# Two-layer modulated encoder trunk with attention, Fourier mixing and feed-forward

A Trainium2 kernel in Tile, and a series of changes to it. Each change is traced through the code, then its result is given.

The kernel runs two encoder layers over 768 tokens, six row tiles of 128, as a list of `Step` objects that `run` emits one after another. Most matrix products use a three-term split: each fp32 operand becomes a rounded `hi` and a residue `lo`, and TensorE accumulates hi·hi, hi·lo and lo·hi in PSUM banks. The up projection of the feed-forward block uses seven half-size products per column pair instead of eight, from blocks that `form_step` and `up_weights` prepare on ScalarE and VectorE. Weights, residual rows and temporaries share the 21 slots of the tag `w`, and `run` loads and splits weights ahead of their steps by distances in microseconds and by `free_blocks()`, which counts live Python references. Semaphores and slot releases are generated from the recorded accesses, and slots of one tag are taken in the order in which the code first writes the tiles.

## The inputs

The reference program's inputs, by name, type and shape:

~~~text
x_prompt: float32 [1, 256, 1024]
x_sample: float32 [1, 512, 1024]
c_prompt: float32 [1, 1024]
c_sample: float32 [1, 1024]
w_ada: float32 [2, 1024, 6144]
b_ada: float32 [2, 6144]
g_mix_pre: float32 [2, 1024]
g_mix_post: float32 [2, 1024]
w_in: float32 [2, 1024, 3392]
g_q: float32 [2, 512]
w_q_b: float32 [2, 512, 1536]
g_kv: float32 [2, 256]
w_kv_b: float32 [2, 256, 2048]
w_attn_o: float32 [2, 1024, 1024]
w_four: float32 [2, 512, 1024]
w_out: float32 [2, 1024, 1024]
g_ffn_pre: float32 [2, 1024]
g_ffn_post: float32 [2, 1024]
w_up: float32 [2, 1024, 5632]
w_conv: float32 [2, 3, 5632]
b_conv: float32 [2, 5632]
w_down: float32 [2, 2816, 1024]
~~~

## The kernel

This version passes the check below. Parts that the changes do not touch are left out, as marked.

~~~python
import sys
from contextlib import ExitStack
import numpy as np
import concourse.bass as bass
import concourse.tile as tile
from concourse import mybir
from concourse.masks import make_identity
from concourse._compat import with_exitstack
F32 = mybir.dt.float32
F32R = mybir.dt.float32r
AF = mybir.ActivationFunctionType
ALU = mybir.AluOpType
AX = mybir.AxisListType
D = 1024
L = 2
NH = 8
QL = 512
DFF = 2816
NF = DFF // 128
EPS = 1e-6
SCALE = 192.0 ** -0.5
OFF_KV, OFF_F, OFF_G = 512, 832, 1344
REQ = ((0, 512), (512, 256))
NT = 6
R_BUFS = 6
D_BUFS = 18
W_BUFS = 21
DMA_SCRATCH = 4096
LA_DMA = 24.0
LA_SPLIT = 10.0
LA_MAX = 50.0
RESERVE = 4
SLACK = 4
RAWS = 4
DIRECT = 0
MM_US = 1.0 / 2400.0
HP = 50
FIXED = 43
KEEP = [0, 0, 0, 2, 3, 0]
def req_of(t):
    return 0 if t < 4 else 1
class Weight:
    def __init__(self, parts, n, split=True, perm=None):
        self.parts, self.n, self.split_, self.perm = parts, n, split, perm
        self.raw = self.hi = self.lo = self.eng = self.load = self.own_split = None
        self.raws = 1
class Step:
    def __init__(self, emit, us, weights=(), hold=0):
        self.emit, self.us, self.weights, self.hold = emit, us, list(weights), hold
@with_exitstack
def encoder_trunk(ctx, tc, a, consts, y_prompt, y_sample):
    nc = tc.nc
    cp = ctx.enter_context(tc.tile_pool(name="const", bufs=1))
    rp = ctx.enter_context(tc.tile_pool(name="rows", bufs=R_BUFS))
    dbl = ctx.enter_context(tc.tile_pool(name="doubles", bufs=D_BUFS))
    wp = ctx.enter_context(tc.tile_pool(name="blocks", bufs=W_BUFS))
    sp = ctx.enter_context(tc.tile_pool(name="small", bufs=24))
    vp = ctx.enter_context(tc.tile_pool(name="vecs", bufs=2))
    pp = ctx.enter_context(tc.tile_pool(name="acc", bufs=8, space=bass.MemoryType.PSUM))
    dp = ctx.enter_context(tc.tile_pool(name="scratch", bufs=1, space=bass.MemoryType.DRAM))
# ... lines 61 to 64 left out
    def row(dt=F32):
        return rp.tile([128, 768], dt, tag="r", name=nm("r"))
    def double(dt=F32, shape=(128, 1536)):
        return dbl.tile(list(shape), dt, tag="d", name=nm("d"))
    def pair():
        d = double(F32R)
        return d[:, 0:768], d[:, 768:1536]
    blocks = []
    def blk(dt=F32, shape=(128, 1024)):
        blocks.append(wp.tile(list(shape), dt, tag="w", name=nm("w")))
        return blocks[-1]
    def free_blocks():
        blocks[:] = [blocks[i] for i in range(len(blocks)) if sys.getrefcount(blocks[i]) > 2]
        return W_BUFS - len(blocks)
    def small(n=2):
        return sp.tile([128, n], F32, tag=f"s{n}", name=nm("s"))
    def bank():
        return pp.tile([128, 512], F32, tag="ps", name=nm("ps"))
    def f(ap):
        return ap.bitcast(F32)
    ident = cp.tile([128, 128], F32, name="ident")
    make_identity(nc, ident)
    neg_half = cp.tile([128, 1], F32, name="neg_half")
    nc.gpsimd.memset(neg_half, -0.5)
    sel = cp.tile([128, 2], F32, name="sel")
    ones = cp.tile([128, 32], F32, name="ones")
    nc.gpsimd.memset(ones, 1.0)
    c32 = cp.tile([128, 8, 32], F32, name="c32")
    nc.vector.memset(c32, 0.0)
    rope_t = cp.tile([128, 4, 64], F32, name="rope_t")
    xs = dp.tile([768, D], F32, name="xs")
    sig_d = dp.tile([8, 128, 768], F32, name="sig_d")
    mb_d = dp.tile([8, 128, 768], F32, name="mb_d")
    mod_d = {(l, seg): dp.tile([2, D], F32, name=f"mod_d_{l}_{seg}") for l in range(L) for seg in range(6)
             if l or seg > 1}
    x_in = [(a["x_sample"][0, t * 128:(t + 1) * 128, :] if t < 4 else
             a["x_prompt"][0, (t - 4) * 128:(t - 3) * 128, :]) for t in range(NT)]
    y_out = [(y_sample[0, t * 128:(t + 1) * 128, :] if t < 4 else
              y_prompt[0, (t - 4) * 128:(t - 3) * 128, :]) for t in range(NT)]
    def w_dma(w):
        if w.load:
            w.load()
            return
        w.raw = blk(F32)
        for off, n, src, shp in w.parts:
            dst = w.raw[:, off:off + n]
# ... lines 111 to 113 left out
    def w_split(w):
        if w.own_split:
            w.own_split()
            return
        if not w.split_:
            return
        w.hi = blk(F32R)
        w.lo = blk(F32R)
        for o_, i_ in w.perm or [(lambda z: z[:, 0:w.n],) * 2]:
            nc.scalar.activation(out=o_(w.hi), in_=i_(w.raw), func=AF.Copy)
            (w.eng or nc.vector).tensor_sub(out=o_(w.lo), in0=i_(w.raw), in1=f(o_(w.hi)))
        w.raw = None
    def w_rows(src2d, k0, nk, c0, n):
        s = src2d[k0 * 128:(k0 + nk) * 128, c0:c0 + n].rearrange("(k p) c -> p k c", p=128)
        return Weight([(0, nk * n, s, ("p (k c) -> p k c", dict(k=nk)))], nk * n)
    def view(w, nk):
        return tuple(z[:, 0:w.n].rearrange("p (k c) -> p k c", k=nk) for z in (w.hi, w.lo))
    def mm3(out, items, stop=True):
        n = len(items)
        for i, (lh, ll, rh, rl) in enumerate(items):
            nc.tensor.matmul(out, lh, rh, start=(i == 0), stop=False)
            nc.tensor.matmul(out, lh, rl, start=False, stop=False)
            nc.tensor.matmul(out, ll, rh, start=False, stop=(stop and i == n - 1))
    def mm3_req(outs, lhs, rhs, first=True, last=True):
        n = len(lhs)
        for k in range(n):
# ... lines 140 to 163 left out
    def load_vecs(l, eng=nc.gpsimd):
        v = vp.tile([128, 3, 128], F32, tag="v", name=nm("v"))
        def rows(src):
            return src.rearrange("(k p) -> k p", p=128)
# ... lines 168 to 213 left out
    def mod_vec(l, seg, dst, k0, n, src):
        if (dst, l, seg) not in state:
            state[dst, l, seg] = vp.tile([128, 8, 2], F32, tag=f"{dst}{seg // 3}", name=nm("m"))
# ... lines 217 to 273 left out
    def mod_cols(l, sh, sc):
# ... lines 275 to 281 left out
        def fin():
            ps = bank()
            nc.tensor.transpose(ps[:, 0:32], box.pop()[0:32, 0:128], ident[0:32, 0:32])
            for i, (dst, seg) in enumerate((("sh", sh), ("sc", sc))):
                state[dst, l, seg] = vp.tile([128, 8, 2], F32, tag=f"{dst}{seg // 3}", name=nm("m"))
# ... lines 287 to 289 left out
    def load_gt(l, seg):
        def emit():
            state["gt", l, seg] = [double()[:, 0:D], double()[:, 0:D]] if seg == 2 else [blk(F32), blk(F32)]
            for r in range(2):
                nc.gpsimd.dma_start(out=state["gt", l, seg][r], in_=mod_d[l, seg][r].partition_broadcast(128))
        return Step(emit, 0)
    def to_h(pair, xns, sc, sh, H, fold):
        r = req_of(2 * pair)
        cols = slice(pair * 256, pair * 256 + 256)
        late = []
        def flush():
# ... lines 301 to 330 left out
    def h_step(sc, sh, pair, fold=None):
        def emit():
            if pair == 0:
                state["H"] = new_h()
            with tc.high_priority(offset=HP if pair < 2 or fold is None else 0):
                to_h(pair, [state.pop(("xn", 2 * pair)), state.pop(("xn", 2 * pair + 1))], state[sc], state[sh], state["H"],
                     fold)
        return Step(emit, 1.7)
    def form_step(sc, sh, pair):
        r = req_of(2 * pair)
        def emit():
            if pair == 0:
                state["FH"] = [(double(F32R, (128, 4, 384)), double(F32R, (128, 4, 384))) for _ in range(7)]
            xns = [state.pop(("xn", 2 * pair)), state.pop(("xn", 2 * pair + 1))]
            c = slice(pair * 128, pair * 128 + 128)
            with tc.high_priority(offset=HP):
                h = [blk(F32, (128, 4, 2, 128)) for _ in range(2)]
                for i in range(4):
                    ps = bank()
# ... lines 350 to 353 left out
                    for kh in range(2):
                        k = i + 4 * kh
                        nc.scalar.activation(out=h[kh][:, i].rearrange("p j c -> p (j c)"),
                                             in_=ps[:, kh * 256:kh * 256 + 256], func=AF.Identity,
                                             scale=state[sc][:, k, r:r + 1], bias=state[sh][:, k, r:r + 1])
                r11, r12, r21, r22 = (h[kh][:, :, j, :] for kh in range(2) for j in range(2))
                t = [blk(F32, (128, 2, 4, 128)) for _ in range(2)]
                t1, t2, t3, t4 = t[0][:, 0], t[0][:, 1], t[1][:, 0], t[1][:, 1]
                def split(i, z):
                    hi, lo = (x[:, :, c] for x in state["FH"][i])
                    nc.scalar.activation(out=hi, in_=z, func=AF.Copy)
                    nc.vector.tensor_sub(out=lo, in0=z, in1=f(hi))
                split(0, r11)
                nc.vector.tensor_sub(out=t1, in0=r12, in1=r11)
                split(4, t1)
                nc.vector.tensor_sub(out=t2, in0=r22, in1=t1)
                split(1, t2)
                split(2, r21)
                nc.vector.tensor_sub(out=t3, in0=r22, in1=r12)
                split(3, t3)
                split(6, r22)
                nc.vector.tensor_sub(out=t4, in0=r21, in1=t2)
                split(5, t4)
        return Step(emit, 1.7)
    def new_h():
        return [pair() for _ in range(8)]
    def add_post(t, dst):
        def emit():
            z, r = state.pop(("z", t))
            x = state["x", t]
            m = small(2)
            for i, (zi, c0, n) in enumerate(z):
                xi = x[:, c0:c0 + n]
                nc.vector.scalar_tensor_tensor(out=xi, in0=zi, scalar=r, in1=xi, op0=ALU.mult, op1=ALU.add)
                mean_square(zi, xi, D, m[:, i:i + 1])
            state["pre", t] = (z, rstd([m[:, i:i + 1] for i in range(len(z))]), dst)
        return Step(emit, 0)
    def pre_step(t, scalar=False):
        def emit():
            z, r, dst = state.pop(("pre", t))
            x = state.pop(("x", t))
            for zi, c0, n in z:
                if scalar:
                    nc.scalar.activation(out=zi, in_=x[:, c0:c0 + n], func=AF.Copy, scale=r)
                else:
                    nc.vector.tensor_scalar_mul(out=zi, in0=x[:, c0:c0 + n], scalar1=r)
            state["xn", t] = lambda k: next(zi[:, k * 128 - c0:k * 128 - c0 + 128] for zi, c0, n in z
                                            if c0 <= k * 128 < c0 + n)
            nc.sync.dma_start(out=dst, in_=x)
        return Step(emit, 0)
    def load_x(src):
        x = blk(F32)
        nc.sync.dma_start(out=x, in_=src)
        return x
    def reverse(k):
        if k % 2 == 0:
            state["R", k // 2] = blk(F32R)
        o = (k % 2) * 512
        for z in state["H"][k]:
# ... lines 413 to 421 left out
    def u_out(U, pair, ps):
        halves = (slice(0, 512), slice(512, 1024))
        if pair == 0:
            U["u"] = blk(F32)
            for p, o in zip(ps, halves):
                nc.scalar.activation(out=U["u"][:, o], in_=p, func=AF.Copy)
            return
        U[pair] = (blk(F32R), blk(F32R))
        if pair == 2:
            for p, o in zip(ps, halves):
                split_from(p, U[2][0][:, o], U[2][1][:, o])
            return
        U[0] = (blk(F32R), blk(F32R))
        u = U.pop("u")
        e = blk(F32)
        for p, o in zip(ps, halves):
            nc.vector.tensor_add(out=e[:, o], in0=u[:, o], in1=p)
# ... lines 439 to 444 left out
    def mixer_in(l, qr, fillers, start=None, tail=None):
# ... lines 446 to 448 left out
        S = state
# ... lines 450 to 459 left out
        def tok_items(t, ws):
            items = []
            for w in ws:
                vh, vl = view(w, w.nk)
                for j in range(w.nk):
                    hi, lo = S["H"][w.k0 + j]
                    c = slice(t * 128, t * 128 + 128)
                    items.append((hi[:, c], lo[:, c], vh[:, j, :], vl[:, j, :]))
            return items
        def drop(ws):
            for w in ws:
                w.hi = w.lo = None
        uw = seg_weights(OFF_F, 512, 2)
        ucols = 24 * 512 * MM_US
        pu = {}
        def u_step(pair, i):
            def emit():
                w = uw[i]
                vh, vl = view(w, 2)
                for j in range(2):
                    for t in (2 * pair, 2 * pair + 1):
                        if i == j == 0:
                            pu[t] = bank()
                        k = 2 * i + j
                        hi, lo = u_lhs(k, t)
                        nc.tensor.matmul(pu[t], hi, vh[:, j], start=(k == 0), stop=False)
                        nc.tensor.matmul(pu[t], hi, vl[:, j], start=False, stop=False)
                        nc.tensor.matmul(pu[t], lo, vh[:, j], start=False, stop=(k == 7))
                if pair == 2:
                    drop([w])
                if i == 3:
                    u_out(S["U", l], pair, [pu.pop(2 * pair), pu.pop(2 * pair + 1)])
# ... lines 492 to 508 left out
        def dft_step(g):
            def emit():
# ... lines 511 to 518 left out
                PQ = S["PQ", l]
# ... lines 520 to 531 left out
        def ch_step(g):
            def put(o, s, e, d):
                h = s // 2
                es = row(F32)
                nc.scalar.activation(out=es[:, 0:h + 1], in_=e, func=AF.Copy)
                nc.vector.tensor_sub(out=o[:, 1:h], in0=es[:, 1:h], in1=d)
                nc.vector.tensor_add(out=o[:, h + 1:s][:, ::-1], in0=es[:, 1:h], in1=d)
                nc.vector.tensor_copy(out=o[:, 0:s:h], in_=es[:, 0:h + 1:h])
            def emit():
# ... lines 541 to 543 left out
                F = S["F", l]
# ... lines 545 to 569 left out
            def emit():
                p, q = bank(), bank()
                vh, vl = view(w, 8)
                mm3_req((p, q[:, 0:256]), [(vh[:, k, :], vl[:, k, :]) for k in range(8)], S["H"])
                drop([w])
                sg = row(F32)
                nc.scalar.activation(out=sg[:, 0:512], in_=p, func=AF.Sigmoid)
                nc.scalar.activation(out=sg[:, 512:768], in_=q[:, 0:256], func=AF.Sigmoid)
                done(sg)
# ... lines 579 to 583 left out
            def emit():
                p, q = bank(), bank()
                vh, vl = view(w, 4)
                c = slice((m % 2) * 128, (m % 2) * 128 + 128)
                mm3_req((p, q[:, 0:256]), [(vh[:, k, c], vl[:, k, c]) for k in range(4)], S["F", l])
                if m % 2:
                    drop([w])
                sg = sgb.pop(m)
                nc.vector.tensor_mul(out=sg[:, 0:512], in0=p, in1=sg[:, 0:512])
                nc.vector.tensor_mul(out=sg[:, 512:768], in0=q[:, 0:256], in1=sg[:, 512:768])
                nc.gpsimd.dma_start(out=mb_d[m], in_=sg)
                if m == 7:
                    S["F", l] = None
# ... lines 597 to 613 left out
        def ckv_step(t):
            def emit():
# ... lines 616 to 629 left out
                tmp = sp.tile([128, 4, 32], F32, tag="kr4", name=nm("kr"), bufs=2)
# ... lines 631 to 641 left out
            def emit():
                ps = bank()
                mm3(ps, tok_items(t, qw))
                if t == 5:
                    drop(qw)
                if t % 2 == 0:
                    stage_q[t // 2] = double()
                st = stage_q[t // 2][:, (t % 2) * 512:(t % 2) * 512 + 512]
                ss = small(1)
                nc.scalar.activation(out=st, in_=ps, func=AF.Square, accum_out=ss)
                r = rstd([ss], 512)
                nc.scalar.activation(out=st, in_=ps, func=AF.Copy, scale=r)
# ... lines 654 to 675 left out
            def emit():
                lat_T(stage_k, 3, [vec["g_kv"][:, 0:1], vec["g_kv"][:, 1:2], None], kall, r)
                if r == 1:
                    stage_k.clear()
                    S["ckv", l], S["kr", l] = kall[0:2], kall[2]
            return Step(emit, 1.3)
        def qT(r):
            def emit():
                lat_T(stage_q, 4, [vec["g_q"][:, b:b + 1] for b in range(4)], S["cq", l], r)
                if r == 1:
                    stage_q.clear()
# ... lines 687 to 700 left out
    def rotary_q(l):
        S = state
# ... lines 703 to 745 left out
        def qr_split(h):
            def emit():
                stk = S.pop(("stk", h))
                Q = row(F32R)
                nc.scalar.activation(out=Q, in_=stk[:, 0:768], func=AF.Copy)
                nc.vector.tensor_sub(out=Q[64:128, :], in0=stk[64:128, 0:768], in1=f(Q[64:128, :]))
                S["Qr", l][h] = Q
            return Step(emit, 0)
        return [qr_step(0), qr_step(1)], [qr_split(h) for h in range(NH)]
    def attention(l, qs, early):
        S = state
# ... lines 757 to 767 left out
            def emit():
                vh, vl = view(w, 2)
                c = slice((h % 2) * 256, (h % 2) * 256 + 128)
                p, q = bank(), bank()
                mm3_req((p, q[:, 0:256]), [(vh[:, k, c], vl[:, k, c]) for k in range(2)], S["ckv", l])
                if h % 2:
                    w.hi = w.lo = None
                hi, lo = pair()
                split_from(p, hi[:, 0:512], lo[:, 0:512])
                split_from(q[:, 0:256], hi[:, 512:768], lo[:, 512:768])
                S["K", l][h] = (hi, lo)
            return Step(emit, 6 * 768 * MM_US, [w])
        def v_step(p, i):
            w = kvw[p]
            def emit():
                vv = [z.rearrange("p (k h c) -> p k h c", k=2, h=2)[:, :, :, 128:256] for z in (w.hi, w.lo)]
                ps = bank()
                for j in range(2):
                    c = slice((2 * i + j) * 128, (2 * i + j) * 128 + 128)
                    mm3(ps[:, j * 256:(j + 1) * 256].rearrange("p (h c) -> p h c", h=2),
                        [(S["ckv", l][k][0][:, c], S["ckv", l][k][1][:, c], vv[0][:, k], vv[1][:, k]) for k in range(2)])
                V = blk(F32R)
                split_from(ps, V[:, 0:512], V[:, 512:1024])
                S["V", l][p, i] = V
# ... lines 792 to 794 left out
            def emit():
                vh, vl = view(w, 4)
                c = slice((h % 2) * 128, (h % 2) * 128 + 128)
                p, q = bank(), bank()
                mm3_req((p, q[:, 0:256]), [(vh[:, k, c], vl[:, k, c]) for k in range(4)], S["cq", l])
                if h % 2:
                    w.hi = w.lo = None
                hi, lo = pair()
                for ps, (c0, s) in ((p, REQ[0]), (q[:, 0:256], REQ[1])):
                    nc.scalar.activation(out=hi[:, c0:c0 + s], in_=ps, func=AF.Copy, scale=SCALE)
                    nc.vector.scalar_tensor_tensor(out=lo[:, c0:c0 + s], in0=ps, scalar=SCALE, in1=f(hi[:, c0:c0 + s]),
                                                   op0=ALU.mult, op1=ALU.subtract)
                S["QN", l][h] = (hi, lo)
                if h == 7:
                    S["cq", l] = None
# ... lines 810 to 812 left out
        def sc_step(u):
            h, r, i = units[u]
            c0, s = REQ[r]
            def emit():
                kh, kl = (z[:, c0:c0 + s] for z in S["K", l][h])
                qh, ql = S["QN", l][h]
                Q = S["Qr", l][h]
                m1, m2 = (z[:, c0:c0 + s] for z in S["kr", l])
                P = blk(F32, (128, 2, 512))
# ... lines 822 to 848 left out
        def tr_step(u):
            h, r, i = units[u]
            s = REQ[r][1]
            def emit():
                P = live.pop(("P", u))
                ph, pl = blk(F32R, (128, 4, 256)), blk(F32R, (128, 4, 256))
                for k2 in range(s // 256):
                    ps = bank()
                    for kk in range(2):
                        for j in range(2):
                            nc.tensor.transpose(ps[:, kk * 256 + j * 128:kk * 256 + j * 128 + 128],
                                                P[:, j, (2 * k2 + kk) * 128:(2 * k2 + kk) * 128 + 128], ident)
                    split_from(ps, ph[:, 2 * k2:2 * k2 + 2, :].rearrange("p k c -> p (k c)"),
                               pl[:, 2 * k2:2 * k2 + 2, :].rearrange("p k c -> p (k c)"))
                live["PT", u] = (ph, pl)
            return Step(emit, s // 256 * 0.45)
        def pv_step(u):
            h, r, i = units[u]
            c0, s = REQ[r]
            def emit():
# ... lines 869 to 873 left out
                for k in range(s // 128):
                    t = c0 // 128 + k
                    V = S["V", l][h // 2, t // 2]
# ... lines 877 to 880 left out
                A = S["AT", l][h]
# ... lines 882 to 890 left out
            def emit():
                t = S["AT", l][h]
                hi, lo = pair()
                nc.scalar.activation(out=hi, in_=t, func=AF.Copy)
                nc.vector.tensor_sub(out=lo, in0=t, in1=f(hi))
                S["AT", l][h] = (hi, lo)
# ... lines 897 to 934 left out
    def mixer_out(l):
        S = state
# ... lines 937 to 940 left out
        def m_step(m, ks):
            def emit():
# ... lines 943 to 969 left out
                if m == 7:
                    S["AT", l] = None
            return Step(emit, 3 * len(ks) * 768 * MM_US, [aw[m]])
        early = [[m_step(0, [0, 1, 2, 3])], [m_step(0, [4, 5])], [m_step(0, [6]), m_step(1, [0, 1, 2, 3])],
                 [m_step(1, [4, 5, 6])]]
        out += [m_step(0, [7]), m_step(1, [7])] + [m_step(m, list(range(8))) for m in range(2, 8)]
        ow = [w_rows(a["w_out"][l], k, 1, 0, 1024) for k in range(8)]
        box = {}
        def wo_step(ts, ks):
            def emit():
# ... lines 980 to 983 left out
                for k in ks:
                    for t in ts:
                        mh, ml = S["MG", l][k][req_of(t)]
                        o = t * 128 - REQ[req_of(t)][0]
                        c = slice(o, o + 128)
                        for half in range(2):
                            o = slice(half * 512, half * 512 + 512)
                            ps = box["ps", t][half]
                            nc.tensor.matmul(ps, mh[:, c], ow[k].hi[:, o], start=(k == 0), stop=False)
                            nc.tensor.matmul(ps, mh[:, c], ow[k].lo[:, o], start=False, stop=False)
                            nc.tensor.matmul(ps, ml[:, c], ow[k].hi[:, o], start=False, stop=(k == 7))
                    if ts[-1] == 5:
                        ow[k].hi = ow[k].lo = None
                if ts[-1] == 5 and ks[-1] == 7:
                    S["MG", l] = None
            return Step(emit, 6 * len(ks) * len(ts) * 512 * MM_US, [ow[k] for k in ks])
        def wo_post(t):
            def emit():
                ps = box.pop(("ps", t))
                m, jk, z = small(2), row(F32), double()[:, 0:D] if t < 2 else blk(F32)
                gt = S["gt", l, 2][req_of(t)]
                for half in range(2):
                    o = slice(half * 512, half * 512 + 512)
                    mean_square(jk[:, 0:512], ps[half], D, m[:, half:half + 1])
                    nc.vector.tensor_mul(out=z[:, o], in0=ps[half], in1=gt[:, o])
                S["x", t] = box.pop(("x", t))
                S["z", t] = ([(z, 0, 1024)], rstd([m[:, 0:1], m[:, 1:2]]))
                if t == 5:
                    S.pop(("gt", l, 2))
# ... lines 1013 to 1023 left out
        out += [po[4], po[5], ad[4], ad[5], pr[4], pr[5]]
        return early, out, h[2]
    CH = [2] * 9 + [4]
    def ffn(l, h_last, fillers, last):
        S = state
        vec = S["vec", l]
        out = []
        G = {}
# ... lines 1032 to 1053 left out
        def up_weights(j):
            A = [w_rows(a["w_up"][l], 0, 8, b * DFF + j * 128, 128) for b in range(2)]
            box = {}
            us = [Weight([], 0) for _ in range(7)]
            def load():
                for i, w in enumerate(A):
                    w_dma(w)
                    box[i] = w.raw
                    w.raw = None
            us[0].load, us[0].raws = load, 2
            for u in us[1:]:
                u.load, u.raws = lambda: None, 0
            def put(i, z):
                w = us[i].home = blk(F32R)
                us[i].hi, us[i].lo = w[:, 0:512], w[:, 512:1024]
                nc.scalar.activation(out=us[i].hi, in_=z, func=AF.Copy)
                nc.vector.tensor_sub(out=us[i].lo, in0=z, in1=f(us[i].hi))
            def l11():
                put(0, box[0][:, 0:512])
            def s1():
                z = box[2] = blk(F32)
                nc.vector.tensor_add(out=z[:, 0:512], in0=box[1][:, 0:512], in1=box[1][:, 512:1024])
                put(1, z[:, 0:512])
            def s2():
                z = box[2]
                nc.vector.tensor_sub(out=z[:, 512:1024], in0=z[:, 0:512], in1=box[0][:, 0:512])
# ... lines 1080 to 1090 left out
            def l22():
                put(6, box.pop(1)[:, 512:1024])
            for u, fn in zip(us, (l11, s1, s2, l12, s3, s4, l22)):
                u.own_split = fn
            return us
        PB = {}
        def up_pair(j, us, parts=((0, 3),)):
            C = {}
            def part(p0, p1, end):
                n = (p1 - p0) * 128
                cols = slice(p0 * 128, p1 * 128)
                B = {}
                def prod(name, u, i, start, after):
                    def emit():
                        if name not in PB:
                            PB[name] = bank()
                        ps = PB[name][:, 0:n]
                        wh, wl = (z.rearrange("p (k c) -> p k c", k=4) for z in (us[u].hi, us[u].lo))
                        xh, xl = S["FH"][i]
                        for k in range(4):
                            x, y = xh[:, k, cols], xl[:, k, cols]
                            nc.tensor.matmul(ps, wh[:, k], x, start=(start and k == 0), stop=False, skip_group_check=True)
                            nc.tensor.matmul(ps, wh[:, k], y, start=False, stop=False, skip_group_check=True)
                            nc.tensor.matmul(ps, wl[:, k], x, start=False, stop=(k == 3), skip_group_check=True)
                        if end:
                            us[u].hi = us[u].lo = us[u].home = None
                        if after:
                            after(ps)
                    return Step(emit, 12 * n * MM_US, [us[u]])
                def half(b, x):
                    if b not in C:
                        C[b] = row(F32)
                    return C[b].rearrange("p (q x c) -> p q x c", x=2, c=128)[:, p0:p1, x, :]
                def q3(z):
                    return z.rearrange("p (q c) -> p q c", c=128)
                def base(name):
                    if name not in PB:
                        w = us[0].hi
                        PB[name] = bank()
                        nc.tensor.matmul(PB[name][:, 0:384], w[:, 0:128], w[:, 0:384], start=True, stop=True)
                    return PB[name][:, 0:n]
                def p1_(ps):
# ... lines 1133 to 1148 left out
                def p4(ps):
                    nc.scalar.activation(out=half(1, 0), in_=q3(ps), func=AF.Copy)
                    if end:
                        conv(j, 1, C.pop(1))
                        finish(j)
                        if j == NF - 1:
                            S["FH"] = None
                            PB.clear()
                return [prod("a", 0, 0, True, p1_), prod("c", 1, 4, True, p5), prod("b", 2, 1, False, p6),
                        prod("a", 3, 2, False, p2), prod("d", 4, 3, False, p7), prod("b", 5, 6, False, p3),
                        prod("d", 6, 5, False, p4)]
            return [part(p0, p1, p1 == 3) for p0, p1 in parts]
        dw = {j: w_rows(a["w_down"][l], j, 1, 0, 1024) for j in range(NF)}
        lc = len(CH) - 1
        Y = {}
        def down_step(c, ts, js=None, by_half=False):
            all_js = list(range(starts[c], starts[c + 1]))
            js = all_js if js is None else js
            def emit():
                for t in ts:
                    if js[0] == all_js[0]:
                        S["yp", t] = [bank(), bank()]
                        if not last:
                            S["x", t] = load_x(xs[t * 128:(t + 1) * 128, :])
                for j, half in [(j, h) for h in range(2) for j in js] if by_half else [(j, h) for j in js for h in range(2)]:
                    gh, gl = G[j]
                    for t in ts:
                        cc = slice(t * 128, t * 128 + 128)
                        o = slice(half * 512, half * 512 + 512)
                        ps = S["yp", t][half]
                        nc.tensor.matmul(ps, gh[:, cc], dw[j].hi[:, o], start=(j == all_js[0]), stop=False)
                        nc.tensor.matmul(ps, gh[:, cc], dw[j].lo[:, o], start=False, stop=False)
                        nc.tensor.matmul(ps, gl[:, cc], dw[j].hi[:, o], start=False, stop=(j == all_js[-1]))
                for j in js if ts[-1] == 5 else []:
                    G.pop(j)
                    dw[j].hi = dw[j].lo = None
            return Step(emit, 6 * len(js) * len(ts) * 512 * MM_US, [dw[j] for j in js])
        YB = []
        dwc = [[Weight([((j - starts[c]) * 512, 512, a["w_down"][l][j * 128:(j + 1) * 128, h * 512:h * 512 + 512], None)
                        for j in range(starts[c], starts[c + 1])], 1024) for h in range(2)] for c in range(lc)]
        def down_unit(c, i):
            js = list(range(starts[c], starts[c + 1]))
            t, half = i % 6, i // 6
            dc = dwc[c][half]
            def emit():
                if c == 0:
                    if i < 3:
                        YB.append(bank())
                    if t not in Y:
                        Y[t] = blk(F32)
                ps = YB[i % 3]
                y = Y[t][:, half * 512:half * 512 + 512]
                if c:
                    nc.scalar.activation(out=ps, in_=y, func=AF.Copy)
                cc = slice(t * 128, t * 128 + 128)
                for j in js:
                    o = slice((j - js[0]) * 512, (j - js[0]) * 512 + 512)
                    gh, gl = G[j]
                    nc.tensor.matmul(ps, gh[:, cc], dc.hi[:, o], start=(c == 0 and j == js[0]), stop=False,
                                     skip_group_check=True)
                    nc.tensor.matmul(ps, gh[:, cc], dc.lo[:, o], start=False, stop=False, skip_group_check=True)
                    nc.tensor.matmul(ps, gl[:, cc], dc.hi[:, o], start=False, stop=(j == js[-1]),
                                     skip_group_check=True)
                nc.scalar.activation(out=y, in_=ps, func=AF.Copy)
                if t == 5:
                    dc.hi = dc.lo = None
                if i == 11:
                    for j in js:
                        G.pop(j)
                    if c == lc - 1:
                        YB.clear()
            return Step(emit, 3 * len(js) * 512 * MM_US, [dc])
        def down_post(t):
            def emit():
                ps, y, gt = S.pop(("yp", t)), Y.pop(t), S["gt", l, 5][req_of(t)]
                m = small(2)
                d = double()
                z = [(d[:, i * 512:(i + 1) * 512], i * 512, 512) for i in range(2)]
                jk = d[:, 1024:1536]
                for i, (_, c0, n) in enumerate(z):
                    yi = y[:, c0:c0 + n]
                    nc.vector.tensor_add(out=yi, in0=ps[i], in1=yi)
                    mean_square(jk, yi, D, m[:, i:i + 1])
                for zi, c0, n in z:
                    nc.vector.tensor_mul(out=zi, in0=y[:, c0:c0 + n], in1=gt[:, c0:c0 + n])
                S["z", t] = (z, rstd([m[:, 0:1], m[:, 1:2]]))
                if t == 5:
                    S.pop(("gt", l, 5))
            return Step(emit, 0)
        tails = {}
        def last_post(t):
            def emit():
                ps, y, gt = S.pop(("yp", t)), Y.pop(t), S["gt", l, 5][req_of(t)]
                m = small(2)
                d = double()
                z, jk = [d[:, i * 512:(i + 1) * 512] for i in range(2)], d[:, 1024:1536]
                for i in range(2):
                    o = slice(i * 512, i * 512 + 512)
                    nc.vector.tensor_add(out=y[:, o], in0=ps[i], in1=y[:, o])
                    mean_square(jk, y[:, o], D, m[:, i:i + 1])
                    nc.vector.tensor_mul(out=z[i], in0=y[:, o], in1=gt[:, o])
                tails[t] = (z, rstd([m[:, 0:1], m[:, 1:2]]))
            return Step(emit, 0)
        def last_out(t):
            def emit():
                (z, r), x = tails.pop(t), S.pop(("x", t))
                for c in range(0, D, 256):
                    o = slice(c, c + 256)
                    nc.vector.scalar_tensor_tensor(out=x[:, o], in0=z[c // 512][:, c % 512:c % 512 + 256], scalar=r,
                                                   in1=x[:, o], op0=ALU.mult, op1=ALU.add)
                    if t == NT - 1 or c % 512:
                        o = slice(c if t == NT - 1 else c - 256, c + 256)
                        nc.sync.dma_start(out=y_out[t][:, o], in_=x[:, o])
            return Step(emit, 0)
        uw = {j: up_weights(j) for j in range(NF)}
        early = up_pair(0, uw[0], ((0, 2), (2, 3)))
        out += early[0] + [h_last] + early[1] + up_pair(1, uw[1])[0]
        units = []
        for j in range(2, NF):
            st = up_pair(j, uw[j])[0]
            if j % 2 == 0 and first[j - 2] < lc:
                units = [down_unit(first[j - 2], i) for i in range(12)]
            slots = [0, 0, 0, 1, 2, 1, 1] if j % 2 == 0 else [1] * 7
            for i in range(7):
                out.append(st[i])
                for _ in range(slots[i] if units else 0):
                    out.append(units.pop(0))
                if i in (2, 6):
                    out += fillers.pop(0) if fillers else []
        assert not fillers
        ds, po = [down_step(lc, [t]) for t in range(NT)], [last_post(t) if last else down_post(t) for t in range(NT)]
        ad = [add_post(t, xs[t * 128:(t + 1) * 128, :]) for t in range(NT)]
        pr = [pre_step(t) for t in range(NT)]
# ... lines 1282 to 1284 left out
        if last:
            out.append(Step(load_xs, 0))
        j0, j1 = list(range(starts[lc], NF - 1)), [NF - 1]
        out += [load_gt(l, 5), down_step(lc, [0], j0), down_step(lc, [1], j0), down_step(lc, [0], j1), po[0]]
        if last:
            lo = [last_out(t) for t in range(NT)]
            out += [down_step(lc, [1], j1), po[1], lo[0]]
            for t in range(2, NT):
                out += [ds[t] if t < NT - 1 else down_step(lc, [t], by_half=True), po[t], lo[t - 1]]
            return out + [lo[NT - 1]]
        d45 = [down_step(lc, [4, 5], [j]) for j in range(starts[lc], NF)]
        h = [h_step(("sc", l + 1, 1), ("sh", l + 1, 0), i, i == 1) for i in range(3)]
        out += [down_step(lc, [1], j1), po[1], ad[0], ad[1], pr[0], ds[2], po[2], pr[1], ad[2], ds[3], po[3], pr[2], ad[3]]
        out += d45[0:1] + [pr[3]] + d45[1:2] + [h[0]] + d45[2:] + [po[4], po[5]]
        def tail(us):
            ws = [u.weights[0] for u in us[0]]
            for w in ws:
                w.eng = nc.gpsimd
            d45[0].weights += ws[0:2]
            d45[1].weights += ws[2:3]
            d45[2].weights += ws[3:4]
            return us[0][0:1] + [h[1]] + us[0][1:] + [ad[4], ad[5]] + us[1][0:2] + [pr[4], pr[5]] + us[1][2:4] + [h[2]] + us[2]
        return out, tail
    def run(steps, fixed):
        start, acc = [], 0.0
        for s in steps:
            start.append(acc)
            acc += s.us
        order, seen = [], set()
        for i, s in enumerate(steps):
            for w in s.weights:
                if id(w) not in seen:
                    seen.add(id(w))
                    order.append((i, w))
        nd = ns = 0
        for i, s in enumerate(steps):
            now = start[i]
            spare = 1 + int(s.us / 3)
            while ns < len(order):
                k, w = order[ns]
                due = k <= i or (k <= i + 1 or start[k] - now <= LA_SPLIT) and free_blocks() >= SLACK
                if k > i and not due and not (spare and start[k] - now <= LA_MAX and free_blocks() >= RESERVE + 2
                                              and nd > ns):
                    break
                if k > i and s.hold:
                    break
                if not due:
                    spare -= 1
                if nd == ns:
                    w_dma(w)
                    nd += 1
                w_split(w)
                ns += 1
            while nd < len(order) and (sum(w.raws for _, w in order[ns:nd]) + order[nd][1].raws
                                       <= (RAWS if not s.hold else s.hold)):
                k, w = order[nd]
                if start[k] - now > LA_MAX or (start[k] - now > LA_DMA and free_blocks() <= RESERVE):
                    break
                w_dma(w)
# ... lines 1344 to 1350 left out
    def start(uw, us, S):
# ... lines 1352 to 1354 left out
        for k in range(8):
            for i in range(2):
                parts = [(s * 512, 512, a["w_ada"][0][i * 512:(i + 1) * 512, s * D + k * 128:s * D + (k + 1) * 128].rearrange(
                    "(j p) c -> p j c", p=128), ("p (j c) -> p j c", dict(j=4))) for s in range(2)]
                ws[k, i] = Weight(parts, 1024, split=False)
        def norm(t):
            def emit():
                x = xl.pop(t)
                jk, ss = blk(F32), small(1)
                mean_square(jk, x, D, ss)
                nc.vector.tensor_scalar_mul(out=x, in0=x, scalar1=rstd([ss]))
# ... lines 1366 to 1382 left out
        def ada(k):
            def emit():
                ps = bank()
                mod_mm(ps[:, 0:256].rearrange("p (s c) -> p s c", s=2),
                       [ws[k, j // 4].raw.rearrange("p (s j c) -> p j s c", s=2, j=4)[:, j % 4] for j in range(8)])
                ws[k, 0].raw = ws[k, 1].raw = None
                m = row(F32)
                nc.scalar.activation(out=m[:, 0:256], in_=ps[:, 0:256], func=AF.Copy)
                mp[k] = m
            early = [] if k % 2 else [uw[k // 2]]
            return Step(emit, 0.9, early + [ws[k, 0], ws[k, 1]], hold=5)
        def fin(k):
            def emit():
# ... lines 1396 to 1399 left out
                for s in range(2):
                    nc.tensor.matmul(p2[:, 2 * s:2 * s + 2], m[:, s * 128:(s + 1) * 128], sel, start=True, stop=True)
                for s in range(2):
                    mod_vec(0, s, "sc" if s else "sh", k, 1, p2[:, 2 * s:2 * s + 2].rearrange("p (k r) -> p k r", r=2))
# ... lines 1404 to 1413 left out
        def grow(k):
            def emit():
                if k == 0:
                    pu.extend(bank() for _ in range(4))
                vh, vl = view(uw[k // 2], 2)
                for t in range(4):
                    hi, lo = u_lhs(k, t)
                    nc.tensor.matmul(pu[t], hi, vh[:, k % 2], start=(k == 0), stop=False)
                    nc.tensor.matmul(pu[t], hi, vl[:, k % 2], start=False, stop=False)
                    nc.tensor.matmul(pu[t], lo, vh[:, k % 2], start=False, stop=(k == 7))
                if k == 7:
                    u_out(S["U", 0], 0, pu[0:2])
                    u_out(S["U", 0], 1, pu[2:4])
                    pu.clear()
# ... lines 1428 to 1435 left out
            def emit():
                if not n:
                    return
                ps = bank()
                for _ in range(n):
                    nc.tensor.matmul(ps[0:32, 0:256], c32[:, 0, :], zeros, start=True, stop=True)
            return Step(emit, 0)
        zeros = cp.tile([128, 256], F32, name="zeros")
        nc.vector.memset(zeros, 0.0)
        K = KEEP
# ... lines 1446 to 1483 left out
def tables():
# ... lines 1485 to 1489 left out
    t["rope_fm"] = np.stack([np.tile(c.T * SCALE, (4, 1)), np.tile(s.T * SCALE, (4, 1))])
# ... lines 1491 to 1504 left out
_INS = ["x_prompt", "x_sample", "c_prompt", "c_sample", "w_ada", "b_ada", "g_mix_pre", "g_mix_post", "w_in", "g_q", "w_q_b",
        "g_kv", "w_kv_b", "w_attn_o", "w_four", "w_out", "g_ffn_pre", "g_ffn_post", "w_up", "w_conv", "b_conv", "w_down"]
_OUTS = [((1, 256, 1024), "float32"), ((1, 512, 1024), "float32")]
def kernel(**inputs):
# ... lines 1509 to 1512 left out
    for name in _INS:
        v = np.ascontiguousarray(inputs[name])
        arrays[f"in_{name}_dram"] = v
        args[name] = nc.dram_tensor(f"in_{name}_dram", v.shape, mybir.dt.from_np(v.dtype), kind="ExternalInput").ap()
    for name, v in tables().items():
        arrays[f"table_{name}_dram"] = v
        consts[name] = nc.dram_tensor(f"table_{name}_dram", v.shape, mybir.dt.from_np(v.dtype), kind="ExternalInput").ap()
    outs = [nc.dram_tensor(f"out_{i}_dram", shape, mybir.dt.from_np(np.dtype(dtype)), kind="ExternalOutput").ap()
# ... lines 1521 to 1526 left out
~~~

## The check

Each version is built for the chip and then run in the instruction-level simulator with its race detector on. The run must end, and the outputs must be finite and agree with the reference within bounds. A version can fail by a data race (a PSUM bank conflict among them), a semaphore race, a deadlock, NaN or inf, wrong values, a read of memory that it has not written, or a refusal by the build. The simulator fills memory that was never written with NaN and refuses most reads of bytes that still belong to an earlier tile. Tile gives a tile its slot at its first write; tiles of one tag take their slots in the order in which the code first writes them, while other ready work may be reordered; a deadlock over slots is found when the kernel is built.

## Change 1, to the kernel above

~~~diff
--- before.py
+++ after.py
@@ -30,7 +30,6 @@
 LA_SPLIT = 10.0
 LA_MAX = 50.0
 RESERVE = 4
-SLACK = 4
 RAWS = 4
 DIRECT = 0
 MM_US = 1.0 / 2400.0
@@ -1064,7 +1063,7 @@
             for u in us[1:]:
                 u.load, u.raws = lambda: None, 0
             def put(i, z):
-                w = us[i].home = blk(F32R)
+                w = blk(F32R)
                 us[i].hi, us[i].lo = w[:, 0:512], w[:, 512:1024]
                 nc.scalar.activation(out=us[i].hi, in_=z, func=AF.Copy)
                 nc.vector.tensor_sub(out=us[i].lo, in0=z, in1=f(us[i].hi))
@@ -1113,7 +1112,7 @@
                             nc.tensor.matmul(ps, wh[:, k], y, start=False, stop=False, skip_group_check=True)
                             nc.tensor.matmul(ps, wl[:, k], x, start=False, stop=(k == 3), skip_group_check=True)
                         if end:
-                            us[u].hi = us[u].lo = us[u].home = None
+                            us[u].hi = us[u].lo = None
                         if after:
                             after(ps)
                     return Step(emit, 12 * n * MM_US, [us[u]])
@@ -1322,7 +1321,7 @@
             spare = 1 + int(s.us / 3)
             while ns < len(order):
                 k, w = order[ns]
-                due = k <= i or (k <= i + 1 or start[k] - now <= LA_SPLIT) and free_blocks() >= SLACK
+                due = k <= i + 1 or start[k] - now <= LA_SPLIT
                 if k > i and not due and not (spare and start[k] - now <= LA_MAX and free_blocks() >= RESERVE + 2
                                               and nd > ns):
                     break
~~~

The change removes SLACK and the free_blocks() condition from due in run, and drops the home attribute that put set and prod cleared. Two things are to be checked: whether every block split early under the new due finds one of the W_BUFS slots without waiting on a later-written tile, and whether us[i].hi and us[i].lo stay valid until their last matmul without home.

Up pair 0's `(0, 2)` products take 12·256/2400 = 1.28 µs each, `h_last` 1.7, the `(2, 3)` products 0.64 and up pair 1's 1.92. Pair 2 starts 28.58 µs after the first product, beyond the 10 µs of the new `due`. The unchanged spare test, `free_blocks() >= RESERVE + 2`, decides about it.

`hi` and `lo` stay valid, since a tile's last access releases its slot. But `free_blocks` keeps a block only while something beside the list holds the tile object, and `put` now leaves only slices, so split up weights read as free. The six steps from `po[4]` and the first product split pair 1; the next two bring pair 2's `l11` and `s1`.

Live then: 14 blocks of pairs 0 and 1, pair 2's two raws, `l11` block and `box[2]`, pair 3's two raws, one `dwc` raw: 21. `h_last` can transpose the `z` tiles into banks, freeing them. The `put` of `s1` waits. The 14 end with products on `FH` columns 256:384, filled from `h` blocks written after it; the other seven have later readers.

Verdict: it deadlocks.

Result: the version deadlocked.

~~~text
DeadlockException: Deadlock detected!
Tile w_1066_6279 (needed by I-6280, InstActivation from kernel.py::1068) is waiting for a slot of tag 'w' of pool 'blocks' (bufs=21); all of that tag's slots are held by w_1015_6054, w_1017_6059, w_1018_6062, w_1019_6064, w_1020_6079, w_1021_6082, w_1030_6136, w_1031_6152, w_1032_6155, w_1033_6170, w_1034_6173, w_1041_6189, w_1047_6204, w_1051_6214, w_1055_6225, w_1056_6231, w_1057_6236, w_1060_6255, w_1061_6258, w_1062_6260, w_1065_6277.
If the tiles on a line above must be live at the same time, raise bufs= for their tag or give some of them another tag.
  line 1521, in kernel: with tile.TileContext(nc) as tc:
~~~

## Change 2, to the kernel above

~~~diff
--- before.py
+++ after.py
@@ -1064,7 +1064,7 @@
             for u in us[1:]:
                 u.load, u.raws = lambda: None, 0
             def put(i, z):
-                w = us[i].home = blk(F32R)
+                w = blk(F32R)
                 us[i].hi, us[i].lo = w[:, 0:512], w[:, 512:1024]
                 nc.scalar.activation(out=us[i].hi, in_=z, func=AF.Copy)
                 nc.vector.tensor_sub(out=us[i].lo, in0=z, in1=f(us[i].hi))
@@ -1322,7 +1322,7 @@
             spare = 1 + int(s.us / 3)
             while ns < len(order):
                 k, w = order[ns]
-                due = k <= i or (k <= i + 1 or start[k] - now <= LA_SPLIT) and free_blocks() >= SLACK
+                due = k <= i + 1 or start[k] - now <= LA_SPLIT
                 if k > i and not due and not (spare and start[k] - now <= LA_MAX and free_blocks() >= RESERVE + 2
                                               and nd > ns):
                     break
~~~

The change stores put's block in a local w instead of us[i].home, leaving prod's clearing line as it is, and makes due in run depend on step distance and LA_SPLIT alone. Two things are to be checked: whether free_blocks() still bounds the remaining lookahead safely once put returns, and whether w_split calls admitted by due leave slots for the blocks that earlier steps write.

`free_blocks` keeps an entry only while `sys.getrefcount(blocks[i]) > 2`, that is, while something beside the list and the call holds the tile object. When `put` returns, `w` is gone and `us[i].hi` and `us[i].lo` are slices. `prod`'s `us[u].home = None` only writes an unused attribute. So every split up block reads as free, and the spare branch passes `free_blocks() >= RESERVE + 2`, one split per step shorter than 3 µs, up to 50 µs ahead.

`due` alone reaches 10 µs, while up pair 2 starts 28.58 µs after the first product, so `due` does not admit it. The spare branch finishes pair 1 by the first product and takes pair 2's `l11` and `s1` at the next two.

Seven blocks each of pairs 0 and 1, pair 2's two raws, `l11` block and `box[2]`, pair 3's two raws and one `dwc` raw hold all 21 slots. The `put` inside `s1` needs another. Pairs 0 and 1 are released by products on `FH` columns 256:384, which `h_last` writes through `h` blocks ordered after that `put`. Nothing can move.

Verdict: it deadlocks.

Result: the version deadlocked.

~~~text
DeadlockException: Deadlock detected!
Tile w_1066_6279 (needed by I-6280, InstActivation from kernel.py::1069) is waiting for a slot of tag 'w' of pool 'blocks' (bufs=21); all of that tag's slots are held by w_1015_6054, w_1017_6059, w_1018_6062, w_1019_6064, w_1020_6079, w_1021_6082, w_1030_6136, w_1031_6152, w_1032_6155, w_1033_6170, w_1034_6173, w_1041_6189, w_1047_6204, w_1051_6214, w_1055_6225, w_1056_6231, w_1057_6236, w_1060_6255, w_1061_6258, w_1062_6260, w_1065_6277.
If the tiles on a line above must be live at the same time, raise bufs= for their tag or give some of them another tag.
  line 1522, in kernel: with tile.TileContext(nc) as tc:
~~~

## Change 3, to the kernel above

~~~diff
--- before.py
+++ after.py
@@ -371,9 +371,10 @@
                 split(2, r21)
                 nc.vector.tensor_sub(out=t3, in0=r22, in1=r12)
                 split(3, t3)
-                split(6, r22)
+                split(4, t1)
                 nc.vector.tensor_sub(out=t4, in0=r21, in1=t2)
                 split(5, t4)
+                split(6, r22)
         return Step(emit, 1.7)
     def new_h():
         return [pair() for _ in range(8)]
@@ -1064,7 +1065,7 @@
             for u in us[1:]:
                 u.load, u.raws = lambda: None, 0
             def put(i, z):
-                w = us[i].home = blk(F32R)
+                w = blk(F32R)
                 us[i].hi, us[i].lo = w[:, 0:512], w[:, 512:1024]
                 nc.scalar.activation(out=us[i].hi, in_=z, func=AF.Copy)
                 nc.vector.tensor_sub(out=us[i].lo, in0=z, in1=f(us[i].hi))
~~~

The change adds a split(4, t1) after split(3, t3), moves split(6, r22) to the end of form_step, and keeps put's block in a local w instead of us[i].home. Two things are to be checked: whether t1 and FH[4] hold the right values at every split and product, and whether splits admitted by free_blocks() >= SLACK fit the W_BUFS slots without a circular wait.

`t1` is `t[0][:, 0]`, and `t2`, `t3` and `t4` have their own halves of `t`, so nothing overwrites `t1` after its `tensor_sub`. The first `split(4, t1)` remains, and the second writes the same `hi` and `lo` into `FH[4]` again. `r22` is never overwritten, so `split(6, r22)` gives the same values later. Every product reads the right factors.

`SLACK` still stands in `due`, but it and `RESERVE + 2` both trust `free_blocks()`. That function sees a block only while the tile object has a holder beside the list; `put` now leaves two slices, so split up weights count as free. Up pair 2 lies 28.58 µs after the first product, within the spare branch's 50. Pair 1 is split by the first product, pair 2's `l11` at the second.

At the third, `s1` writes `box[2]`, making 21: 14 blocks of pairs 0 and 1, pair 2's two raws, `l11` and `box[2]`, pair 3's two raws, one `dwc` raw. Its `put` waits on the 14, they wait on `FH` columns from `h_last`, and the `h` blocks of `h_last` come after the `put`.

Verdict: it deadlocks.

Result: the version deadlocked.

~~~text
DeadlockException: Deadlock detected!
Tile w_1066_6283 (needed by I-6284, InstActivation from kernel.py::1070) is waiting for a slot of tag 'w' of pool 'blocks' (bufs=21); all of that tag's slots are held by w_1015_6056, w_1017_6061, w_1018_6064, w_1019_6066, w_1020_6081, w_1021_6084, w_1030_6140, w_1031_6156, w_1032_6159, w_1033_6174, w_1034_6177, w_1041_6193, w_1047_6208, w_1051_6218, w_1055_6229, w_1056_6235, w_1057_6240, w_1060_6259, w_1061_6262, w_1062_6264, w_1065_6281.
If the tiles on a line above must be live at the same time, raise bufs= for their tag or give some of them another tag.
  line 1523, in kernel: with tile.TileContext(nc) as tc:
~~~

## Change 4, to the kernel above

This one passes the check and is taken as given; later changes start from it.

~~~diff
--- before.py
+++ after.py
@@ -30,7 +30,6 @@
 LA_SPLIT = 10.0
 LA_MAX = 50.0
 RESERVE = 4
-SLACK = 4
 RAWS = 4
 DIRECT = 0
 MM_US = 1.0 / 2400.0
@@ -1113,7 +1112,7 @@
                             nc.tensor.matmul(ps, wh[:, k], y, start=False, stop=False, skip_group_check=True)
                             nc.tensor.matmul(ps, wl[:, k], x, start=False, stop=(k == 3), skip_group_check=True)
                         if end:
-                            us[u].hi = us[u].lo = us[u].home = None
+                            us[u].hi = us[u].lo = None
                         if after:
                             after(ps)
                     return Step(emit, 12 * n * MM_US, [us[u]])
@@ -1322,7 +1321,7 @@
             spare = 1 + int(s.us / 3)
             while ns < len(order):
                 k, w = order[ns]
-                due = k <= i or (k <= i + 1 or start[k] - now <= LA_SPLIT) and free_blocks() >= SLACK
+                due = k <= i + 1 or start[k] - now <= LA_SPLIT
                 if k > i and not due and not (spare and start[k] - now <= LA_MAX and free_blocks() >= RESERVE + 2
                                               and nd > ns):
                     break
~~~

## Change 5, on top of change 4

~~~diff
--- before.py
+++ after.py
@@ -364,15 +364,15 @@
                     nc.vector.tensor_sub(out=lo, in0=z, in1=f(hi))
                 split(0, r11)
                 nc.vector.tensor_sub(out=t1, in0=r12, in1=r11)
-                split(4, t1)
                 nc.vector.tensor_sub(out=t2, in0=r22, in1=t1)
                 split(1, t2)
                 split(2, r21)
                 nc.vector.tensor_sub(out=t3, in0=r22, in1=r12)
                 split(3, t3)
-                split(6, r22)
+                split(4, t1)
                 nc.vector.tensor_sub(out=t4, in0=r21, in1=t2)
                 split(5, t4)
+                split(6, r22)
         return Step(emit, 1.7)
     def new_h():
         return [pair() for _ in range(8)]
@@ -1063,7 +1063,7 @@
             for u in us[1:]:
                 u.load, u.raws = lambda: None, 0
             def put(i, z):
-                w = us[i].home = blk(F32R)
+                w = blk(F32R)
                 us[i].hi, us[i].lo = w[:, 0:512], w[:, 512:1024]
                 nc.scalar.activation(out=us[i].hi, in_=z, func=AF.Copy)
                 nc.vector.tensor_sub(out=us[i].lo, in0=z, in1=f(us[i].hi))
@@ -1183,40 +1183,36 @@
                     dw[j].hi = dw[j].lo = None
             return Step(emit, 6 * len(js) * len(ts) * 512 * MM_US, [dw[j] for j in js])
         YB = []
-        dwc = [[Weight([((j - starts[c]) * 512, 512, a["w_down"][l][j * 128:(j + 1) * 128, h * 512:h * 512 + 512], None)
-                        for j in range(starts[c], starts[c + 1])], 1024) for h in range(2)] for c in range(lc)]
         def down_unit(c, i):
             js = list(range(starts[c], starts[c + 1]))
-            t, half = i % 6, i // 6
-            dc = dwc[c][half]
+            t, half = i // 2, i % 2
             def emit():
                 if c == 0:
                     if i < 3:
                         YB.append(bank())
-                    if t not in Y:
+                    if half == 0:
                         Y[t] = blk(F32)
                 ps = YB[i % 3]
                 y = Y[t][:, half * 512:half * 512 + 512]
                 if c:
                     nc.scalar.activation(out=ps, in_=y, func=AF.Copy)
                 cc = slice(t * 128, t * 128 + 128)
+                o = slice(half * 512, half * 512 + 512)
                 for j in js:
-                    o = slice((j - js[0]) * 512, (j - js[0]) * 512 + 512)
                     gh, gl = G[j]
-                    nc.tensor.matmul(ps, gh[:, cc], dc.hi[:, o], start=(c == 0 and j == js[0]), stop=False,
+                    nc.tensor.matmul(ps, gh[:, cc], dw[j].hi[:, o], start=(c == 0 and j == js[0]), stop=False,
                                      skip_group_check=True)
-                    nc.tensor.matmul(ps, gh[:, cc], dc.lo[:, o], start=False, stop=False, skip_group_check=True)
-                    nc.tensor.matmul(ps, gl[:, cc], dc.hi[:, o], start=False, stop=(j == js[-1]),
+                    nc.tensor.matmul(ps, gh[:, cc], dw[j].lo[:, o], start=False, stop=False, skip_group_check=True)
+                    nc.tensor.matmul(ps, gl[:, cc], dw[j].hi[:, o], start=False, stop=(j == js[-1]),
                                      skip_group_check=True)
                 nc.scalar.activation(out=y, in_=ps, func=AF.Copy)
-                if t == 5:
-                    dc.hi = dc.lo = None
                 if i == 11:
                     for j in js:
                         G.pop(j)
+                        dw[j].hi = dw[j].lo = None
                     if c == lc - 1:
                         YB.clear()
-            return Step(emit, 3 * len(js) * 512 * MM_US, [dc])
+            return Step(emit, 3 * len(js) * 512 * MM_US, [dw[j] for j in js])
         def down_post(t):
             def emit():
                 ps, y, gt = S.pop(("yp", t)), Y.pop(t), S["gt", l, 5][req_of(t)]
@@ -1260,8 +1256,8 @@
                         nc.sync.dma_start(out=y_out[t][:, o], in_=x[:, o])
             return Step(emit, 0)
         uw = {j: up_weights(j) for j in range(NF)}
-        early = up_pair(0, uw[0], ((0, 2), (2, 3)))
-        out += early[0] + [h_last] + early[1] + up_pair(1, uw[1])[0]
+        early = [up_pair(j, uw[j], ((0, 2), (2, 3))) for j in range(2)]
+        out += early[0][0] + early[1][0][0:2] + [h_last] + early[1][0][2:] + early[0][1] + early[1][1]
         units = []
         for j in range(2, NF):
             st = up_pair(j, uw[j])[0]
~~~

The change reorders form_step's splits, drops home in put, makes down_unit take full dw[j] rows tile by tile, and runs column parts of up_pair 0 and 1 around h_last. Two things are to be checked: whether the up weights, dw, Y and h_last blocks fit W_BUFS without a circular wait, and whether the PB banks and C rows keep each part's sums separate.

Up pair 0's `(0, 2)` products fill 8.96 µs, pair 1's first two start at 8.96 and 10.24, `h_last` follows at 11.52, and pair 2 starts at 28.58. At `po[4]`, `due` covers pair 0 and pair 1's `l11`, and the spare branch adds `s1`. The next five steps split the rest of pair 1, and the first product's turn takes pair 2's `l11`, because `put` keeps no tile object and `free_blocks()` misses all these blocks.

`RAWS` admits the raws of `dw[0]` and `dw[1]` and pair 3's two. With 14 blocks of pairs 0 and 1, pair 2's two raws and its `l11` block, 21 slots are taken. At the second product's turn `s1` executes `z = box[2] = blk(F32)`, whose `tensor_add` waits. Pairs 0 and 1 end in their `(2, 3)` parts, which read `FH` columns that `h_last` fills from `h` blocks written after `box[2]`; the other seven have later readers. The circle is closed.

Each `up_pair` call owns its `C`, and parts use `PB` one after another, so the sums are not mixed; the slots stop the build.

Verdict: it deadlocks.

Result: the version deadlocked.

~~~text
DeadlockException: Deadlock detected!
Tile w_1064_6263 (needed by I-6264, InstTensorTensor from kernel.py::1074) is waiting for a slot of tag 'w' of pool 'blocks' (bufs=21); all of that tag's slots are held by w_1015_6054, w_1017_6059, w_1018_6062, w_1019_6064, w_1020_6079, w_1021_6082, w_1030_6136, w_1031_6152, w_1032_6155, w_1033_6170, w_1035_6175, w_1036_6178, w_1037_6180, w_1043_6194, w_1049_6208, w_1053_6219, w_1057_6230, w_1058_6235, w_1059_6240, w_1060_6243, w_1061_6245.
If the tiles on a line above must be live at the same time, raise bufs= for their tag or give some of them another tag.
  line 1517, in kernel: with tile.TileContext(nc) as tc:
~~~

## Change 6, on top of change 4

~~~diff
--- before.py
+++ after.py
@@ -30,6 +30,7 @@
 LA_SPLIT = 10.0
 LA_MAX = 50.0
 RESERVE = 4
+SLACK = 4
 RAWS = 4
 DIRECT = 0
 MM_US = 1.0 / 2400.0
@@ -364,15 +365,15 @@
                     nc.vector.tensor_sub(out=lo, in0=z, in1=f(hi))
                 split(0, r11)
                 nc.vector.tensor_sub(out=t1, in0=r12, in1=r11)
-                split(4, t1)
                 nc.vector.tensor_sub(out=t2, in0=r22, in1=t1)
                 split(1, t2)
                 split(2, r21)
                 nc.vector.tensor_sub(out=t3, in0=r22, in1=r12)
                 split(3, t3)
-                split(6, r22)
+                split(4, t1)
                 nc.vector.tensor_sub(out=t4, in0=r21, in1=t2)
                 split(5, t4)
+                split(6, r22)
         return Step(emit, 1.7)
     def new_h():
         return [pair() for _ in range(8)]
@@ -1063,7 +1064,7 @@
             for u in us[1:]:
                 u.load, u.raws = lambda: None, 0
             def put(i, z):
-                w = us[i].home = blk(F32R)
+                w = blk(F32R)
                 us[i].hi, us[i].lo = w[:, 0:512], w[:, 512:1024]
                 nc.scalar.activation(out=us[i].hi, in_=z, func=AF.Copy)
                 nc.vector.tensor_sub(out=us[i].lo, in0=z, in1=f(us[i].hi))
@@ -1183,40 +1184,36 @@
                     dw[j].hi = dw[j].lo = None
             return Step(emit, 6 * len(js) * len(ts) * 512 * MM_US, [dw[j] for j in js])
         YB = []
-        dwc = [[Weight([((j - starts[c]) * 512, 512, a["w_down"][l][j * 128:(j + 1) * 128, h * 512:h * 512 + 512], None)
-                        for j in range(starts[c], starts[c + 1])], 1024) for h in range(2)] for c in range(lc)]
         def down_unit(c, i):
             js = list(range(starts[c], starts[c + 1]))
-            t, half = i % 6, i // 6
-            dc = dwc[c][half]
+            t, half = i // 2, i % 2
             def emit():
                 if c == 0:
                     if i < 3:
                         YB.append(bank())
-                    if t not in Y:
+                    if half == 0:
                         Y[t] = blk(F32)
                 ps = YB[i % 3]
                 y = Y[t][:, half * 512:half * 512 + 512]
                 if c:
                     nc.scalar.activation(out=ps, in_=y, func=AF.Copy)
                 cc = slice(t * 128, t * 128 + 128)
+                o = slice(half * 512, half * 512 + 512)
                 for j in js:
-                    o = slice((j - js[0]) * 512, (j - js[0]) * 512 + 512)
                     gh, gl = G[j]
-                    nc.tensor.matmul(ps, gh[:, cc], dc.hi[:, o], start=(c == 0 and j == js[0]), stop=False,
+                    nc.tensor.matmul(ps, gh[:, cc], dw[j].hi[:, o], start=(c == 0 and j == js[0]), stop=False,
                                      skip_group_check=True)
-                    nc.tensor.matmul(ps, gh[:, cc], dc.lo[:, o], start=False, stop=False, skip_group_check=True)
-                    nc.tensor.matmul(ps, gl[:, cc], dc.hi[:, o], start=False, stop=(j == js[-1]),
+                    nc.tensor.matmul(ps, gh[:, cc], dw[j].lo[:, o], start=False, stop=False, skip_group_check=True)
+                    nc.tensor.matmul(ps, gl[:, cc], dw[j].hi[:, o], start=False, stop=(j == js[-1]),
                                      skip_group_check=True)
                 nc.scalar.activation(out=y, in_=ps, func=AF.Copy)
-                if t == 5:
-                    dc.hi = dc.lo = None
                 if i == 11:
                     for j in js:
                         G.pop(j)
+                        dw[j].hi = dw[j].lo = None
                     if c == lc - 1:
                         YB.clear()
-            return Step(emit, 3 * len(js) * 512 * MM_US, [dc])
+            return Step(emit, 3 * len(js) * 512 * MM_US, [dw[j] for j in js])
         def down_post(t):
             def emit():
                 ps, y, gt = S.pop(("yp", t)), Y.pop(t), S["gt", l, 5][req_of(t)]
@@ -1260,8 +1257,8 @@
                         nc.sync.dma_start(out=y_out[t][:, o], in_=x[:, o])
             return Step(emit, 0)
         uw = {j: up_weights(j) for j in range(NF)}
-        early = up_pair(0, uw[0], ((0, 2), (2, 3)))
-        out += early[0] + [h_last] + early[1] + up_pair(1, uw[1])[0]
+        early = [up_pair(j, uw[j], ((0, 2), (2, 3))) for j in range(2)]
+        out += early[0][0] + early[1][0][0:2] + [h_last] + early[1][0][2:] + early[0][1] + early[1][1]
         units = []
         for j in range(2, NF):
             st = up_pair(j, uw[j])[0]
~~~

The change defines SLACK, reorders form_step's splits, drops home in put, feeds down_unit from dw[j] instead of dwc, and interleaves the column parts of up_pair 0 and 1 around h_last. Two things are to be checked: whether each YB bank accumulates onto the matching Y half in the new order, and whether blocks held across h_last and the down units leave slots for all earlier-written blocks.

Unit `i` takes `t, half = i // 2, i % 2`, copies that half of `Y[t]` into `YB[i % 3]` when `c` is not 0, adds its two `j` and copies back to the same `y`. For `c` of 0 the first matmul starts the bank over 512 columns. The Trainium skill (PSUM — Partial Sum Buffer) states that ScalarE writes leave the written bits alone, so later chunks add onto the copied half. The accumulation holds, as do the moved `form_step` splits, each `FH` entry being written once.

`SLACK` is defined but no line reads it. `put` keeps only slices, so `free_blocks()` omits split up weights, and the spare branch runs on: pair 1 is complete by `pr[5]`, and pair 2's `l11` comes at the first product, though pair 2 starts 28.58 µs later.

Held are 14 blocks of pairs 0 and 1, pair 2's two raws and `l11` block, the raws of `dw[0]` and `dw[1]`, and pair 3's two raws: 21. The `tensor_add` of `s1` then needs `box[2]`. The 14 are freed by `(2, 3)` parts behind `h_last`, and the `h` blocks of `h_last` stand behind `box[2]`.

Verdict: it deadlocks.

Result: the version deadlocked.

~~~text
DeadlockException: Deadlock detected!
Tile w_1064_6263 (needed by I-6264, InstTensorTensor from kernel.py::1075) is waiting for a slot of tag 'w' of pool 'blocks' (bufs=21); all of that tag's slots are held by w_1015_6054, w_1017_6059, w_1018_6062, w_1019_6064, w_1020_6079, w_1021_6082, w_1030_6136, w_1031_6152, w_1032_6155, w_1033_6170, w_1035_6175, w_1036_6178, w_1037_6180, w_1043_6194, w_1049_6208, w_1053_6219, w_1057_6230, w_1058_6235, w_1059_6240, w_1060_6243, w_1061_6245.
If the tiles on a line above must be live at the same time, raise bufs= for their tag or give some of them another tag.
  line 1518, in kernel: with tile.TileContext(nc) as tc:
~~~
